# A change to a kernel

A Trainium2 kernel in Tile. Each change is traced through the code before it is run; then its result is given, and at the end why.

## The inputs

From the reference program:

~~~python
D_MODEL = 1024
BATCH = 1
SEQ = 256
DEPTH = 2
CTX_LEN = 256
GRID_W = 64
BRANCH_W = 256
N_BRANCH = 4
CONF_K = 31
SCONV_K = 3
DIFF_HEADS = 4
DIFF_DK = 32
DIFF_DV = 2 * DIFF_DK
RET_HEADS = 4
RET_DK = 32
RET_DV = 2 * RET_DK
RET_CHUNK = 128
Q_BLOCK = 128
ROPE_BASE = 10000.0
N_EXPERTS = 16
N_GROUPS = 4
EXPERTS_PER_GROUP = N_EXPERTS // N_GROUPS
TOP_K = 2
D_FF_EXPERT = 512
MOE_BLOCK = 256
EPS = 1e-6
IN_SPLITS = (2 * BRANCH_W,
             3 * BRANCH_W,
             DIFF_HEADS * 2 * DIFF_DK,
             DIFF_HEADS * 2 * DIFF_DK,
             DIFF_HEADS * DIFF_DV,
             RET_HEADS * RET_DK,
             RET_HEADS * RET_DK,
             RET_HEADS * RET_DV,
             BRANCH_W)
IN_COLS = sum(IN_SPLITS)
kernel_name = 'hybrid_gated_branch_dit_moe'
~~~

The reference program's inputs, by name, type and shape:

~~~text
x: float32 [1, 256, 1024]
c: float32 [1, 1024]
ctx: float32 [1, 256, 1024]
c_ctx: float32 [1024]
w_mod: float32 [2, 1024, 6144]
b_mod: float32 [2, 6144]
g_norm1: float32 [2, 1024]
g_norm2: float32 [2, 1024]
w_in: float32 [2, 1024, 2816]
conv_a_w: float32 [2, 31, 256]
conv_a_b: float32 [2, 256]
conv_a_g: float32 [2, 256]
conv_a_beta: float32 [2, 256]
conv_b_w: float32 [2, 3, 256]
lam_q1: float32 [2, 32]
lam_k1: float32 [2, 32]
lam_q2: float32 [2, 32]
lam_k2: float32 [2, 32]
diff_g: float32 [2, 64]
ret_ld_f: float32 [2, 4]
ret_ld_b: float32 [2, 4]
w_gate: float32 [2, 1024, 4096]
b_gate: float32 [2, 4096]
w_branch: float32 [2, 4, 256, 1024]
w_o: float32 [2, 1024, 1024]
w_router: float32 [1024, 16]
b_router: float32 [16]
w1_e: float32 [2, 16, 1024, 512]
w3_e: float32 [2, 16, 1024, 512]
w2_e: float32 [2, 16, 512, 1024]
g_final: float32 [1024]
~~~

## The kernel

This version passes the check below. Parts that the changes do not touch are left out, as marked.

~~~python
import math
from contextlib import ExitStack, contextmanager
import numpy as np
import concourse.bass as bass
import concourse.tile as tile
from concourse import mybir
from concourse._compat import with_exitstack
F32 = mybir.dt.float32
F32R = mybir.dt.float32r
I32 = mybir.dt.int32
AF = mybir.ActivationFunctionType
OP = mybir.AluOpType
AX = mybir.AxisListType.X
D = 1024
KT = D // 128
SEQ = 256
NTOK = 512
DEPTH = 2
NEXP = 16
EPS = 1e-6
CONV_K = 31
PAD = CONV_K // 2
# ... lines 23 to 28 stand in the diff
                  ("dg", 1), ("bgate", 32), ("ldf", 1), ("ldb", 1), ("ldf4", 4), ("ldb4", 4), ("lam", 128),
                  ("gfin", 8), ("brout", 16), ("wr", 256)):
    PAR[_name] = (_n, _w)
    _n += _w
# ... lines 33 to 35 left out
for _name, _w in (("ident", 128), ("bo64", 128), ("ubef", 128), ("bo2", 2), ("hm", 4), ("rk16", 16), ("rk4", 4),
# ... lines 37 to 44 left out
NDYN = NEXP - NSTAT
SCAP = (128,) * NSTAT
DCAP = ((160, 160, 128, 128, 128, 128, 128, 64, 64, 64, 32, 32, 32, 32),
        (128, 128, 64, 64, 64, 64) + (32,) * 8)
SSTART = tuple(128 * i for i in range(NSTAT))
DSTART = tuple(tuple(sum(SCAP) + sum(c[:r]) for r in range(NDYN)) for c in DCAP)
# ... lines 51 to 57 stand in the diff
         ((2, 0, 128), (3, 0, 128)),
         ((4, 0, 128), (5, 0, 128)),
         ((6, 0, 128), (7, 0, 64), (8, 0, 64))), (
         (("s0", 0, 128), ("s1", 0, 128)),
# ... lines 62 to 64 left out
def slot_of(l, x):
    return SSTART[int(x[1:])] if isinstance(x, str) else DSTART[l][x]
def cap_of(l, x):
    return SCAP[int(x[1:])] if isinstance(x, str) else DCAP[l][x]
@with_exitstack
def trunk_kernel(ctx: ExitStack, tc: tile.TileContext, x_d, c_d, wmod_d, win_d, wgb_d, wo_d, wexp_d, par_d, cst_d,
                 cst2_d, out_d):
    nc = tc.nc
    V, S, G, PE = nc.vector, nc.scalar, nc.gpsimd, nc.tensor
    per = ctx.enter_context(tc.tile_pool(name="per", bufs=1))
    dram = ctx.enter_context(tc.tile_pool(name="dram", bufs=1, space=bass.MemoryType.DRAM))
    psa = ctx.enter_context(tc.tile_pool(name="psa", bufs=2, space=bass.MemoryType.PSUM))
    extra = {"pool": None, "mm": 0, "aux": 0}
    def ptile(tag):
        extra[tag] += 1
        p = extra["pool"] if extra["pool"] is not None and extra[tag] % 2 else psa
        return p.tile([128, 512], F32, name=tag, tag=tag, bufs=2)
    def pmm():
        return ptile("mm")
    def paux():
        return ptile("aux")
    @contextmanager
    def more_psum(name):
        with tc.tile_pool(name=name, bufs=2, space=bass.MemoryType.PSUM, reuse_waits="tile") as p:
# ... lines 89 to 102 left out
    big = ctx.enter_context(tc.tile_pool(name="big", bufs=1))
    xs = dram.tile([128, KT, SEQ], F32, name="xs")
    X = {}
    def load_x(l, chunk):
        X[0] = big.tile([128, KT, NTOK], F32, name="xT", tag="big")
        T = NTOK if l == 0 else SEQ
        src = x_d.rearrange("p (k t) -> p k t", k=KT) if l == 0 else xs
# ... lines 110 to 118 left out
    ident = C("ident")
# ... lines 120 to 126 left out
    S.activation(cexp, cT, AF.Exp, scale=-1.0)
    V.tensor_scalar(cexp, cexp, 1.0, None, op0=OP.add)
# ... lines 129 to 133 left out
    def split(src, hi, lo, scale=None):
# ... lines 135 to 149 left out
        for tt in range(n):
# ... lines 151 to 153 left out
    def row_bcast(r, n):
        bc = paux()
        for tt in range(n):
            PE.matmul(bc[:, tt * 128:(tt + 1) * 128], lhsT=r[:, tt:tt + 1].to_broadcast([128, 128]), rhs=ident,
                      start=True, stop=True)
        return bc
    def token_rstd(ssq, T, denom, pool, c0=0):
        return row_bcast(col_rstd(ssq, c0, T, denom, pool), T // 128)
    def add_sq(ssq, k, c0, T, pool):
        if k == 0:
            S.activation(ssq[:, c0:c0 + T], X[0][:, 0, c0:c0 + T], AF.Square)
        else:
            sq = pool.tile([128, NTOK], F32, name="k2", tag="k2", bufs=7)
            S.activation(sq[:, :T], X[0][:, k, c0:c0 + T], AF.Square)
            V.tensor_add(ssq[:, c0:c0 + T], ssq[:, c0:c0 + T], sq[:, :T])
    def mod_chunk(l, j, raw):
        ps = paux()
        for k in range(KT):
            r = raw()
            nc.sync.dma_start(r, wmod_d[l, j, :, k * 512:(k + 1) * 512])
# ... lines 174 to 180 stand in the diff
            PE.transpose(pt[:, b * 128:(b + 1) * 128], part[:, b * 128:(b + 1) * 128], ident)
        V.tensor_reduce(modr[l][:, 4 * j:4 * j + 4, :],
                        pt.rearrange("p (b g m) -> p b m g", b=4, g=4)[:, :, 0:2, :], axis=AX, op=OP.add)
# ... lines 184 to 189 left out
                                   op0=OP.add, op1=OP.mult)
    per_l = {}
    def expert_raw(l):
# ... lines 193 to 203 stand in the diff
        NS = T // SEQ
        lam_init = 0.8 - 0.6 * math.exp(-0.3 * l)
        with ExitStack() as es:
# ... lines 207 to 212 stand in the diff
                return att.tile(list(shape), dt, name="k8", tag="k8", bufs=2)
            def k4(shape=(128, 1024)):
                return att.tile(list(shape), F32, name="k4", tag="k4", bufs=4)
# ... lines 216 to 219 left out
            def raw():
                return sp.tile([128, 512], F32, name="mraw", tag="mraw", bufs=3)
# ... lines 222 to 224 left out
            def wprep():
                if wseq:
                    src, n = wseq.pop(0)
                    r = sp.tile([128, 1280], F32, name="raw", tag="raw", bufs=4)
                    nc.sync.dma_start(r[:, :n], src)
                    hi = sp.tile([128, 1280], F32R, name="whi", tag="whi", bufs=3)
                    lo = sp.tile([128, 1280], F32R, name="wlo", tag="wlo", bufs=3)
                    split(r[:, :n], hi[:, :n], lo[:, :n])
                    ready.append((hi, lo))
            def wchunk():
                while wseq and len(ready) < 3:
# ... lines 236 to 240 left out
            hH = [hp.tile([128, NTOK], F32R, name="hH", tag="hH", bufs=8) for _ in range(KT)]
            hL = [hp.tile([128, NTOK], F32R, name="hL", tag="hL", bufs=8) for _ in range(KT)]
            A1, sh1 = aff[l][:, 0], modr[l][:, 0:8]
            ssq = k2()
            for c0, n in (((0, NTOK),) if l == 0 else ((0, SEQ), (SEQ, SEQ))):
                for k in range(KT):
                    add_sq(ssq, k, c0, n, wk)
                bc = token_rstd(ssq, n, D, wk, c0)
                for k in range(KT):
# ... lines 250 to 252 left out
                    for s in range(n // SEQ):
                        sl = slice(s * SEQ, (s + 1) * SEQ)
                        st_ = c0 // SEQ + s
                        S.activation(hf[:, sl], t[:, sl], AF.Identity, scale=A1[:, k, st_:st_ + 1],
                                     bias=sh1[:, k, st_:st_ + 1])
                    split(hf[:, :n], hH[k][:, c0:c0 + n], hL[k][:, c0:c0 + n])
            def mm3(ps, w, xh, xl, kts, n, T_):
                hi, lo = w
                N = len(kts)
                for i, (ws, xs) in enumerate(kts):
                    PE.matmul(ps[:, :T_], lhsT=hi[:, ws], rhs=xh(xs), start=(i == 0), stop=False)
# ... lines 264 to 280 stand in the diff
                        hp.tile([128, 2, T], F32R, name="yL", tag="yL", bufs=2))
            Y = {}
            if l == 0:
                def mods():
                    for ll, js in ((0, range(4, 12)), (1, range(12))):
                        for j in js:
                            mod_chunk(ll, j, raw)
                            yield
# ... lines 289 to 291 left out
            def run_mod():
                next(mod_gen, None)
# ... lines 294 to 298 left out
            for c in range(2):
                gt = zchunk(T)
                tg = k2()
                S.activation(tg[:, :T], gt[:, :T], AF.Tanh, scale=0.5)
                a = zchunk(T)
                V.scalar_tensor_tensor(upad[:, c, :, PAD:PAD + SEQ], tg[:, :T].rearrange("p (s t) -> p s t", s=NS), 1.0,
                                       a[:, :T].rearrange("p (s t) -> p s t", s=NS), op0=OP.add, op1=OP.mult)
            def conformer():
                cw, cb, cg, cbeta = (Pm(l, n) for n in ("cw", "cb", "cg", "cbeta"))
                acc = k8(shape=(128, 2, NS, SEQ))
# ... lines 309 to 326 left out
                s0, s1 = k2(), k2()
# ... lines 328 to 349 left out
            def rope(ps, dst, T_):
                z = k2()
                S.activation(z[:, :T_], ps[:, :T_], AF.Copy)
                sh = k2()
                V.stream_shuffle(sh[:, :SEQ], z[:, :SEQ], SWAP)
                G.tensor_mul(sh[:, :SEQ], sh[:, :SEQ], sin)
                V.tensor_mul(dst[:, :SEQ], z[:, :SEQ], cos)
                V.tensor_add(dst[:, :SEQ], dst[:, :SEQ], sh[:, :SEQ])
                if T_ > SEQ:
                    V.tensor_copy(dst[:, SEQ:T_], z[:, SEQ:T_])
            qr = att.tile([128, 2, T], F32, name="qr")
            kr = att.tile([128, 2, NTOK], F32, name="kr")
            for c in range(2):
                rope(zchunk(T), qr[:, c], T)
                run_mod()
            for c in range(2):
                rope(zchunk(NTOK), kr[:, c], NTOK)
                run_mod()
            vt = att.tile([128, 4, 512], F32, name="vt")
            vps = [pmm() for _ in range(4)]
            for j in range(4):
                hi, lo = wchunk()
                for s in range(2):
                    k = 2 * j + s
                    for tt in range(4):
                        tsl = slice(tt * 128, (tt + 1) * 128)
                        wsl = slice(s * 512, (s + 1) * 512)
# ... lines 377 to 383 stand in the diff
                S.activation(vt[:, tt], vps[tt], AF.Copy)
            def block_stats(src, denom_cols, c, st, n):
                for tt in range(n):
                    PE.matmul(st[:, (tt * 2 + c) * 2:(tt * 2 + c) * 2 + 2], lhsT=src[:, tt * 128:(tt + 1) * 128],
                              rhs=C("bo2"), start=True, stop=True)
            def block_bcast(r, c, n):
# ... lines 390 to 392 left out
                bc = paux()
                for tt in range(n):
                    PE.matmul(bc[:, tt * 128:(tt + 1) * 128], lhsT=rw[:, tt].rearrange("p h d -> p (h d)"), rhs=ident,
                              start=True, stop=True)
                return bc
            def retention():
# ... lines 399 to 402 left out
                for h in range(4):
# ... lines 404 to 406 left out
                    S.activation(M[:, h].rearrange("p j i -> p (j i)"), arg, AF.Exp)
# ... lines 408 to 415 left out
                for i in range(2):
                    V.tensor_mul(kd[:, i], rk[:, SEQ:], dec[:, 2 + i])
                    tp = paux()
# ... lines 419 to 476 left out
            def attention():
# ... lines 478 to 492 left out
                for s in range(NS):
# ... lines 494 to 496 left out
                    for c in range(2):
                        po = paux()
                        for hh in range(2):
# ... lines 500 to 505 left out
                            for qt in range(2):
# ... lines 507 to 528 left out
                                tp = paux()
                                for j in range(nkt):
                                    PE.transpose(tp[:, j * 128:(j + 1) * 128], e[:, 0, j * 128:(j + 1) * 128], ident)
                                S.activation(aT[:, :nkt, qt * 128:(qt + 1) * 128],
                                             tp[:, :nk].rearrange("p (j q) -> p j q", j=nkt), AF.Copy)
                                yield
                            for j in range(nkt):
                                PE.matmul(po[64 * hh:64 * hh + 64, :SEQ],
                                          lhsT=vt[:, k0 // 128 + j, 64 * h:64 * h + 64], rhs=aT[:, j],
                                          start=(j == 0), stop=(j == nkt - 1), tile_position=(0, 64 * hh))
                        S.activation(o[:, c, s * SEQ:(s + 1) * SEQ], po[:, :SEQ], AF.Copy)
                        yield
                st = paux()
                for c in range(2):
                    sq = k2()
                    S.activation(sq[:, :T], o[:, c, :T], AF.Square)
# ... lines 545 to 549 left out
                yield
# ... lines 551 to 553 left out
                    V.scalar_tensor_tensor(o[:, c, :T], o[:, c, :T], dg, bc[:, :T], op0=OP.mult, op1=OP.mult)
                    split(o[:, c, :T], Y[2][0][:, c], Y[2][1][:, c])
                yield
# ... lines 557 to 565 stand in the diff
                ps = zchunk(T)
                t = k2()
                S.activation(t[:, :T], ps[:, :T], AF.Tanh, scale=0.5)
                V.scalar_tensor_tensor(rgs[:, c], t[:, :T], 1.0, ps[:, :T], op0=OP.add, op1=OP.mult)
                run_mod()
            side[0].append(retention())
            Y[1] = ys()
            sw = Pm(l, "sw")
            for c in range(2):
                cg = zchunk(T)
                cgs = k2()
                S.activation(cgs[:, :T], cg[:, :T], AF.Copy)
                xv = zchunk(T)
# ... lines 579 to 592 left out
            acc = big.tile([128, KT, T], F32, name="acc", tag="big")
# ... lines 594 to 596 left out
            for bi, br in enumerate(BRANCHES):
                while Y[br] is None:
                    run_side(1)
                if bi == 3:
                    run_side(10 ** 6)
                    att_es.close()
                    rl = es_r.enter_context(tc.tile_pool(name=f"rl{l}", bufs=1, side="right", reuse_waits="tile"))
                    per_l[l] = {"ssq": rl.tile([128, T], F32, name="ssq2"), "lg": rl.tile([128, T], F32, name="lg"),
                                "wr": rl.tile([128, KT, 2, 16], F32, name="wr2"),
                                "lc": rl.tile([128, 2, 16], F32, name="lc"),
                                "raw": es_r.enter_context(tc.tile_pool(name=f"eraw{l}", bufs=1, side="right",
                                                                       reuse_waits="tile"))}
                    prefetch(l)
                for m in range(KT):
                    wg = wchunk()
                    ps = pmm()
                    mm3(ps, wg, lambda k: hH[k][:, :T], lambda k: hL[k][:, :T],
                        [(slice(k * 128, (k + 1) * 128), k) for k in range(KT)], KT, T)
                    pb = pmm()
                    mm3(pb, wg, lambda c: Y[br][0][:, c], lambda c: Y[br][1][:, c],
                        [(slice(1024 + c * 128, 1152 + c * 128), c) for c in range(2)], 2, T)
                    t = k2((128, T))
                    S.activation(t, ps[:, :T], AF.Tanh, scale=0.5, bias=hbg[:, br * 8 + m:br * 8 + m + 1])
                    if bi == 0:
                        V.scalar_tensor_tensor(acc[:, m], t, 1.0, pb[:, :T], op0=OP.add, op1=OP.mult)
                    else:
# ... lines 623 to 629 stand in the diff
                run_mod()
            wr = Pm(l, "wr").rearrange("p (k e) -> p k e", k=KT)
            lcp = paux()
            for s in range(2):
                V.tensor_tensor(per_l[l]["wr"][:, :, s], wr[:, :, :16],
# ... lines 635 to 639 left out
            V.tensor_copy(per_l[l]["lc"][:, :NS], lcp[:, :16 * NS].rearrange("p (s e) -> p s e", s=NS))
            mH = [hp.tile([128, T], F32R, name="hH", tag="hH", bufs=8) for _ in range(KT)]
            mL = [hp.tile([128, T], F32R, name="hL", tag="hL", bufs=8) for _ in range(KT)]
            for k in range(KT):
                split(acc[:, k], mH[k], mL[k], 0.5)
            load_x(l, 1)
            ssq2 = per_l[l]["ssq"]
            plog = paux()
            wr2 = per_l[l]["wr"]
            for m in range(KT):
                w = wchunk()
                ps = pmm()
                mm3(ps, w, lambda k: mH[k], lambda k: mL[k],
                    [(slice(k * 128, (k + 1) * 128), k) for k in range(KT)], KT, T)
                for s in range(NS):
                    sl = slice(s * SEQ, (s + 1) * SEQ)
# ... lines 656 to 662 left out
    def moe(l):
        last = l == DEPTH - 1
        T = SEQ if last else NTOK
        NT = T // 128
        NS = T // SEQ
        OV0 = NSLOT[l]
        batches = BATCH[l]
        with ExitStack() as es:
            if not last:
                es.enter_context(more_psum(f"psm{l}"))
            else:
                pacc = es.enter_context(tc.tile_pool(name="pacc", bufs=1, space=bass.MemoryType.PSUM, reuse_waits="tile"))
            rt = es.enter_context(tc.tile_pool(name=f"rt{l}", bufs=1, reuse_waits="tile"))
            ep = es.enter_context(tc.tile_pool(name=f"ep{l}", bufs=1, reuse_waits="tile"))
            ovi = rt.tile([128, 32], I32, name="ovi")
            eidi = rt.tile([128, NDYN], I32, name="eidi")
# ... lines 679 to 683 left out
            with ExitStack() as es2:
                rp = es2.enter_context(tc.tile_pool(name=f"rp{l}", bufs=1, reuse_waits="tile"))
# ... lines 686 to 751 left out
                key = rp.tile([128, NDYN], F32, name="key")
# ... lines 753 to 804 left out
                ovf = rp.tile([128, 32], F32, name="ovf")
                V.memset(ovf, 0.0)
                V.tensor_reduce(ovf[:, 0:16], ev, axis=AX, op=OP.add)
                V.tensor_scalar(ovf[:, 0:16], ovf[:, 0:16], float(NEXP - 1), None, op0=OP.min)
                V.tensor_copy(ovf[:, 16:17], incl[:, 15:16])
                V.tensor_copy(ovi, ovf)
                for b in range(2):
                    h2 = []
                    for k in range(4 * b, 4 * b + 4):
# ... lines 814 to 816 left out
                        for s in range(NS):
                            S.activation(h[:, s * SEQ:(s + 1) * SEQ], t[:, s * SEQ:(s + 1) * SEQ], AF.Identity,
                                         scale=A2[:, k, s:s + 1], bias=sh2[:, k, s:s + 1])
                        h2.append(h)
                    for tt in range(NT):
                        tp = pmm()
                        for k in range(4):
                            PE.transpose(tp[:, k * 128:(k + 1) * 128], h2[k][:, tt * 128:(tt + 1) * 128], ident)
                        S.activation(hTH[tt][:, b * 512:(b + 1) * 512], tp, AF.Copy)
                        V.tensor_sub(hTL[tt][:, b * 512:(b + 1) * 512], tp,
                                     hTH[tt][:, b * 512:(b + 1) * 512].bitcast(F32))
            wk2 = es.enter_context(tc.tile_pool(name=f"wm{l}", bufs=1, reuse_waits="tile"))
            xin = {}
            comb = {}
# ... lines 831 to 841 stand in the diff
                        V.tensor_scalar(ow[:, tt, :n], sl[:, :n], slf[:, tt, 1:2], w12[:, tt, 1:2], op0=OP.is_equal,
                                        op1=OP.mult)
                        V.tensor_add(ow[:, tt, :n], ow[:, tt, :n], t[:, :n])
                        V.tensor_scalar(oh[:, tt, :n], ow[:, tt, :n], 0.0, None, op0=OP.is_gt)
                    else:
# ... lines 847 to 868 stand in the diff
                per = 512 // n
                for d in range(0, KT, per):
                    ps = paux()
                    for i in range(per):
                        for tt in range(NT):
                            for h, src in ((0, hTH), (1, hTL)):
                                PE.matmul(ps[:, i * n:(i + 1) * n], lhsT=src[tt][:, (d + i) * 128:(d + i + 1) * 128],
                                          rhs=oh[:, tt, :n], start=(tt == 0 and h == 0),
                                          stop=(tt == NT - 1 and h == 1))
                    pv = ps.rearrange("p (i n) -> p i n", i=per)
                    for o, m, t in dst:
                        if len(t) == 2:
                            S.activation(t[0][:, d:d + per], pv[:, :, o:o + m], AF.Copy)
# ... lines 882 to 892 stand in the diff
                        i += 1
                        while i < len(es_) and slot_of(l, es_[i][0]) + es_[i][1] == st + n:
                            n += es_[i][2]
                            i += 1
# ... lines 897 to 917 stand in the diff
                for n in range(2):
# ... lines 919 to 1003 stand in the diff
                else:
                    w = 8 * n
                    for g in range(128 // n):
                        if g % 2:
                            V.tensor_copy(y[:, g * w:(g + 1) * w], ps[n * g:n * g + n, :w])
                        else:
                            S.activation(y[:, g * w:(g + 1) * w], ps[n * g:n * g + n, :w], AF.Copy)
                if x == "ovf":
                    nc.sync.dma_start(ybuf[bass.ds(ovreg[0], 128)], y)
                else:
                    a = slot_of(l, x) + s0
                    nc.sync.dma_start(ybuf[a:a + n], y)
            def put_l1(x, s0, n, ps):
                (w, o), off, u, b = comb[x]
# ... lines 1018 to 1020 left out
                if (b, u) not in ystack:
                    ystack[b, u] = [wk2.tile([128, D], F32, name="ys", tag="ys", bufs=2), 0]
                y = ystack[b, u]
                w_ = 8 * n
                for g in range(128 // n):
                    if g % 2:
                        V.tensor_copy(y[0][off:off + n, g * w_:(g + 1) * w_], ps[n * g:n * g + n, :w_])
                    else:
                        S.activation(y[0][off:off + n, g * w_:(g + 1) * w_], ps[n * g:n * g + n, :w_], AF.Copy)
# ... lines 1030 to 1032 left out
            put = put_l1 if last else put_l0
            ovreg = [None]
            if last:
                acc = [pacc.tile([128, 512], F32, name=f"acc{i}") for i in range(4)]
                zr = wk2.tile([128, 128], F32R, name="zr")
# ... lines 1038 to 1067 stand in the diff
                ovreg[0] = OV0 + it * 128
                def fill(sl):
                    ob = wk2.tile([128, 1], F32, name="ob")
                    V.tensor_copy(ob, C("obase")[:, bass.ds(it, 1)])
# ... lines 1072 to 1087 stand in the diff
                for m in range(KT):
                    V.scalar_tensor_tensor(X[0][:, m, :SEQ], acc[m // 2][:, (m % 2) * 256:(m % 2) * 256 + 256],
                                           modr[l][:, 40 + m, 0:1], X[0][:, m, :SEQ], op0=OP.mult, op1=OP.add)
            else:
# ... lines 1092 to 1098 stand in the diff
                    V.tensor_scalar(g[1], g[1], w12[:, tt, 1:2], None, op0=OP.mult)
                    V.scalar_tensor_tensor(g[0], g[0], w12[:, tt, 0:1], g[1], op0=OP.mult, op1=OP.add)
                    for b in range(2):
                        tp = paux()
                        for k in range(4):
                            PE.transpose(tp[:, k * 128:(k + 1) * 128], g[0][:, (4 * b + k) * 128:(4 * b + k + 1) * 128],
                                         ident)
                        for k in range(4):
                            m = 4 * b + k
                            sl = slice(tt * 128, (tt + 1) * 128)
                            V.scalar_tensor_tensor(X[0][:, m, sl], tp[:, k * 128:(k + 1) * 128],
                                                   modr[l][:, 40 + m, tt // 2:tt // 2 + 1], X[0][:, m, sl], op0=OP.mult,
# ... lines 1111 to 1118 left out
    with ExitStack() as es:
        fp = es.enter_context(tc.tile_pool(name="fin", bufs=1))
# ... lines 1121 to 1134 left out
    def put(name, v):
        o, w = CST[name]
        cst[:, o:o + w] = v
# ... lines 1138 to 1165 left out
    ps = np.broadcast_to(np.stack([t + 1, SEQ - t, SEQ - 1 - t, t]).reshape(1, -1), (128, 1024))
    return cst, np.concatenate([dp, dm, ps], axis=1).astype(f)
def _layout(inp):
# ... lines 1169 to 1192 left out
    w13 = np.concatenate([a["w1_e"].reshape(DEPTH, NEXP, KT, 128, 512), a["w3_e"].reshape(DEPTH, NEXP, KT, 128, 512)],
                         axis=-1)
    wexp = np.concatenate([w13, a["w2_e"].reshape(DEPTH, NEXP, 4, 128, 1024)], axis=2)
    par = np.zeros((DEPTH, 128, NPAR), np.float32)
    def put(name, v):
        o, w_ = PAR[name]
        par[:, :, o:o + w_] = v
# ... lines 1200 to 1238 left out
~~~

## The check

Each version is built for the chip and then run in the instruction-level simulator with its race detector on. The run must end, and the outputs must be finite and agree with the reference within bounds. A version can fail by a data race, a semaphore race, a deadlock, NaN or inf, wrong values, a read of memory that it has not written, or a refusal by the build. The simulator fills memory that was never written with NaN and refuses most reads of bytes that still belong to an earlier tile. Tile gives a tile its slot at its first write; tiles of one tag take their slots in the order in which the code first writes them, while other ready work may be reordered; a deadlock over slots is found when the kernel is built.

## Change 1, to the kernel above

~~~diff
--- before.py
+++ after.py
@@ -23,6 +23,9 @@
 BRANCHES = (1, 0, 2, 3)
 ZCOLS = (256, 0, 384, 128, 1280, 1408, 1536, 1664, None, 2048, 2176, 2560, 2688, 768, 1024, 512, 896, 1152, 640)
 SWAP = [(i + 16) % 32 for i in range(32)]
+ZS = ((2, 2), (2, 1))
+VS = ((2, 2), (2, 2))
+GS = ((2, 4), (2, 2))
 PAR = {}
 _n = 0
 for _name, _w in (("bmod", 48), ("g1", 8), ("g2", 8), ("cw", 62), ("cb", 2), ("cg", 2), ("cbeta", 2), ("sw", 6),
@@ -51,7 +54,17 @@
 NSLOT = tuple(sum(SCAP) + sum(c) for c in DCAP)
 NOVF = (9, 8)
 NRAW = (12, 14)
-ORDER = ("s0", "s1", 0, 13, 1, 12, 2, 11, 3, 10, 4, 9, 5, 8, 6, 7)
+ORDER = (("s0", "s1", 0, 13, 1, 12, 2, 11, 3, 10, 4, 9, 5, 8, 6, 7),
+         ("s0", "s1", 13, 0, 12, 1, 11, 2, 10, 3, 9, 4, 8, 5, 7, 6))
+LEAD = (14, 14)
+def steps_of(l):
+    out, prev = [], None
+    for x in ORDER[l]:
+        out += [(x, k) for k in range(8)]
+        if prev is not None:
+            out += [(prev, k) for k in range(8, 12)]
+        prev = x
+    return out + [(prev, k) for k in range(8, 12)]
 BATCH = ((("s0", 0, 128), ("s1", 0, 128)),
          ((0, 0, 128), (1, 0, 128)),
          ((0, 128, 32), (1, 128, 32), (9, 0, 64), (10, 0, 32), (11, 0, 32), (12, 0, 32), (13, 0, 32)),
@@ -174,7 +187,7 @@
             q = k // 2
             PE.matmul(ps[32 * q:32 * q + 32, :], lhsT=cs[:, k, :], rhs=r, start=(k % 2 == 0), stop=(k % 2 == 1),
                       tile_position=(0, 32 * q))
-        part = modw.tile([128, 512], F32, name="modp", tag="modp", bufs=1)
+        part = modw[0].tile([128, 512], F32, name="modp", tag="modp", bufs=1)
         S.activation(part, ps, AF.Copy)
         pt = paux()
         for b in range(4):
@@ -193,11 +206,13 @@
         return per_l[l]["raw"].tile([128, 1024], F32, name="eraw", tag="eraw", bufs=NRAW[l])
     def prefetch(l):
         per_l[l]["pre"] = []
-        for i in range(NRAW[l]):
+        for x, k in steps_of(l)[:NRAW[l]]:
+            if not isinstance(x, str):
+                break
             r = expert_raw(l)
-            nc.sync.dma_start(r, wexp_d[l, i // 12, i % 12])
+            nc.sync.dma_start(r, wexp_d[l, int(x[1:]), k])
             per_l[l]["pre"].append(r)
-    modw = ctx.enter_context(tc.tile_pool(name="modw", bufs=1))
+    modw = [None]
     def mixers(l, es_r):
         last = l == DEPTH - 1
         T = SEQ if last else NTOK
@@ -207,6 +222,7 @@
             sp = es.enter_context(tc.tile_pool(name=f"strm{l}", bufs=1, reuse_waits="tile"))
             hp = es.enter_context(tc.tile_pool(name=f"h{l}", bufs=1, reuse_waits="tile"))
             wk = es.enter_context(tc.tile_pool(name=f"wk{l}", bufs=1, reuse_waits="tile"))
+            modw[0] = sp
             att_es = ExitStack()
             att = att_es.enter_context(tc.tile_pool(name=f"att{l}", bufs=1, side="right", reuse_waits="tile"))
             def k8(dt=F32, shape=(128, 2048)):
@@ -264,17 +280,20 @@
                     PE.matmul(ps[:, :T_], lhsT=hi[:, ws], rhs=xl(xs), start=False, stop=False)
                     PE.matmul(ps[:, :T_], lhsT=lo[:, ws], rhs=xh(xs), start=False, stop=(i == N - 1))
             side = ([], [])
-            def run_side(n):
-                for q in side:
-                    for _ in range(n):
+            credit = [0, 0]
+            def run_side(*n):
+                for i, q in enumerate(side):
+                    credit[i] += n[i % len(n)]
+                    while credit[i] >= 1:
+                        credit[i] -= 1
                         while q and next(q[0], 1):
                             q.pop(0)
-            def zchunk(T_, n_side=1):
+            def zchunk(T_, n_side=ZS[l]):
                 w = wchunk()
                 ps = pmm()
                 mm3(ps, w, lambda k: hH[k][:, :T_], lambda k: hL[k][:, :T_],
                     [(slice(k * 128, (k + 1) * 128), k) for k in range(KT)], KT, T_)
-                run_side(n_side)
+                run_side(*n_side)
                 return ps
             def ys():
                 return (hp.tile([128, 2, T], F32R, name="yH", tag="yH", bufs=2),
@@ -377,7 +396,7 @@
                         PE.matmul(vps[tt], lhsT=hH[k][:, tsl], rhs=hi[:, wsl], start=(k == 0), stop=False)
                         PE.matmul(vps[tt], lhsT=hH[k][:, tsl], rhs=lo[:, wsl], start=False, stop=False)
                         PE.matmul(vps[tt], lhsT=hL[k][:, tsl], rhs=hi[:, wsl], start=False, stop=(k == KT - 1))
-                run_side(2)
+                run_side(*VS[l])
                 if j % 2:
                     run_mod()
             for tt in range(4):
@@ -557,9 +576,9 @@
             side[0].append(attention())
             rq = att.tile([128, NTOK], F32, name="rq")
             rk = att.tile([128, NTOK], F32, name="rk")
-            rope(zchunk(T, 2), rq, T)
+            rope(zchunk(T), rq, T)
             run_mod()
-            rope(zchunk(NTOK, 2), rk, NTOK)
+            rope(zchunk(NTOK), rk, NTOK)
             run_mod()
             rgs = att.tile([128, 2, T], F32, name="rgs")
             for c in range(2):
@@ -623,7 +642,7 @@
                         pr = k2((128, T))
                         V.scalar_tensor_tensor(pr, t, 1.0, pb[:, :T], op0=OP.add, op1=OP.mult)
                         G.tensor_add(acc[:, m], acc[:, m], pr)
-                    run_side(4 if l == 0 else 3)
+                    run_side(*GS[l])
                     if m % 2:
                         run_mod()
             for _ in range(20):
@@ -831,11 +850,12 @@
             def onehot(fill, n):
                 sl = wk2.tile([128, 256], F32, name="sl", tag="sl", bufs=1)
                 fill(sl)
-                oh = wk2.tile([128, NT, 256], F32R, name="oh", tag="oh", bufs=1)
+                oh = rt.tile([128, NT, 256], F32R, name="oh", tag="oh", bufs=1)
+                ow = None
                 if last:
-                    ow = wk2.tile([128, NT, 256], F32, name="ow", tag="ow", bufs=1)
+                    ow = rt.tile([128, NT, 256], F32, name="ow", tag="ow", bufs=1)
                 for tt in range(NT):
-                    t = wk2.tile([128, 256], F32, name="oht", tag="oht", bufs=2)
+                    t = wk2.tile([128, 256], F32, name="oht", tag="oht", bufs=1)
                     if last:
                         V.tensor_scalar(t[:, :n], sl[:, :n], slf[:, tt, 0:1], w12[:, tt, 0:1], op0=OP.is_equal,
                                         op1=OP.mult)
@@ -847,22 +867,20 @@
                         V.tensor_scalar(t[:, :n], sl[:, :n], slf[:, tt, 0:1], None, op0=OP.is_equal)
                         V.scalar_tensor_tensor(oh[:, tt, :n], sl[:, :n], slf[:, tt, 1:2], t[:, :n], op0=OP.is_equal,
                                                op1=OP.add)
-                units = []
-                if last:
-                    for u in range(n // 128):
-                        tp = paux()
-                        for tt in range(NT):
-                            PE.transpose(tp[:, tt * 128:(tt + 1) * 128], ow[:, tt, u * 128:(u + 1) * 128], ident)
-                        w = wk2.tile([128, 1], F32, name="wsl", tag="wsl", bufs=6)
-                        V.tensor_reduce(w, tp[:, :T], axis=AX, op=OP.add)
-                        o = wk2.tile([128, T], F32R, name="ohs", tag="ohs", bufs=6)
-                        V.tensor_scalar(o, tp[:, :T], 0.0, None, op0=OP.is_gt)
-                        units.append((w, o))
-                return oh, units
+                return oh, ow
+            def unit(ow, u):
+                tp = paux()
+                for tt in range(NT):
+                    PE.transpose(tp[:, tt * 128:(tt + 1) * 128], ow[:, tt, u * 128:(u + 1) * 128], ident)
+                w = wk2.tile([128, 1], F32, name="wsl", tag="wsl", bufs=6)
+                V.tensor_reduce(w, tp[:, :T], axis=AX, op=OP.add)
+                o = wk2.tile([128, T], F32R, name="ohs", tag="ohs", bufs=6)
+                V.tensor_scalar(o, tp[:, :T], 0.0, None, op0=OP.is_gt)
+                return w, o
             def xtiles(full, n):
                 if full:
-                    return (wk2.tile([128, KT, 128], F32R, name="xh", tag="xh", bufs=2),
-                            wk2.tile([128, KT, 128], F32R, name="xl", tag="xl", bufs=2))
+                    return (wk2.tile([128, KT, 128], F32R, name="xh", tag="xh", bufs=2 if last else 3),
+                            wk2.tile([128, KT, 128], F32R, name="xl", tag="xl", bufs=2 if last else 3))
                 return (wk2.tile([128, KT, n], F32, name=f"xf{n}", tag=f"xf{n}",
                                  bufs=(8 if last else 6) if n == 32 else (4 if last else 3)),)
             def gather_x(oh, n, dst):
@@ -882,11 +900,11 @@
                             V.tensor_sub(t[1][:, d:d + per], pv[:, :, o:o + m], t[0][:, d:d + per].bitcast(F32))
                         else:
                             S.activation(t[0][:, d:d + per], pv[:, :, o:o + m], AF.Copy)
+                    yield
             def batch(b):
+                es_ = batches[b]
                 def fill(sl):
-                    o = 0
-                    i = 0
-                    es_ = batches[b]
+                    o = i = 0
                     while i < len(es_):
                         st = slot_of(l, es_[i][0]) + es_[i][1]
                         n = es_[i][2]
@@ -897,21 +915,30 @@
                         G.iota(sl[:, o:o + n], pattern=[[1, n]], base=st, channel_multiplier=0,
                                allow_small_or_imprecise_dtypes=True)
                         o += n
-                oh, units = onehot(fill, 256)
+                oh, ow = onehot(fill, 256)
+                yield
                 dst, o = [], 0
-                for x, s0, n in batches[b]:
+                for x, s0, n in es_:
                     t = xtiles(n == 128, n)
                     xin[x, s0] = t
-                    if last:
-                        comb[x] = (units[o // 128], o % 128, o // 128, b)
                     dst.append((o, n, t))
                     o += n
-                gather_x(oh, 256, dst)
+                yield from gather_x(oh, 256, dst)
+                if last:
+                    us = []
+                    for u in range(2):
+                        us.append(unit(ow, u))
+                        yield
+                    o = 0
+                    for x, s0, n in es_:
+                        comb[x] = (us[o // 128], o % 128, o // 128, b)
+                        o += n
             def wsplit(r):
                 hi = ep.tile([128, 1024], F32R, name="whi", tag="whi", bufs=3)
                 lo = ep.tile([128, 1024], F32R, name="wlo", tag="wlo", bufs=3)
                 split(r, hi, lo)
                 return hi, lo
+            later = []
             def combine(ysrc, w, o):
                 yh = wk2.tile([128, D], F32R, name="yh", tag="yh", bufs=1)
                 yl = wk2.tile([128, D], F32R, name="yl", tag="yl", bufs=1)
@@ -919,85 +946,111 @@
                     sl = slice(n * 512, (n + 1) * 512)
                     S.activation(yh[:, sl], ysrc[n], AF.Copy, scale=w)
                     V.scalar_tensor_tensor(yl[:, sl], ysrc[n], w, yh[:, sl].bitcast(F32), op0=OP.mult, op1=OP.subtract)
-                for d in range(KT):
-                    for t in (yh, yl):
-                        PE.matmul(acc[d // 2][:, (d % 2) * 256:(d % 2) * 256 + 256], lhsT=t[:, d * 128:(d + 1) * 128],
-                                  rhs=o, start=False, stop=False, skip_group_check=True)
+                def mms():
+                    for d in range(KT):
+                        for t in (yh, yl):
+                            PE.matmul(acc[d // 2][:, (d % 2) * 256:(d % 2) * 256 + 256],
+                                      lhsT=t[:, d * 128:(d + 1) * 128], rhs=o, start=False, stop=False,
+                                      skip_group_check=True)
+                later.append(mms)
             ystack = {}
-            def expert(x, get, parts, put):
-                p1 = p3 = None
-                small = None
-                for s0, n in parts:
-                    if n == 128:
-                        p1, p3 = pmm(), pmm()
-                    else:
-                        small = (s0, n, pmm() if p1 is None else paux())
-                for k in range(KT):
-                    r = get(k)
-                    if p1 is not None:
-                        hi, lo = wsplit(r)
-                        xh, xl = xin[x, 0]
-                        for ps, o in ((p1, 0), (p3, 512)):
-                            PE.matmul(ps, lhsT=xh[:, k], rhs=hi[:, o:o + 512], start=(k == 0), stop=False)
-                            PE.matmul(ps, lhsT=xh[:, k], rhs=lo[:, o:o + 512], start=False, stop=False)
-                            PE.matmul(ps, lhsT=xl[:, k], rhs=hi[:, o:o + 512], start=False, stop=(k == KT - 1))
-                    if small is not None:
-                        s0, n, ps = small
+            est = {}
+            def parts_of(x):
+                n = cap_of(l, x)
+                return [(0, n)] if n <= 128 else [(0, 128), (128, n - 128)]
+            def up(x, parts, k, r, hl):
+                if k == 0:
+                    e = est[x] = {}
+                    for s0, n in parts:
+                        if n == 128:
+                            e["p1"], e["p3"] = pmm(), pmm()
+                        else:
+                            e["small"] = (s0, n, pmm() if len(parts) == 1 else paux())
+                e = est[x]
+                if hl is not None:
+                    hi, lo = hl
+                    xh, xl = xin[x, 0]
+                    for ps, o in ((e["p1"], 0), (e["p3"], 512)):
+                        PE.matmul(ps, lhsT=xh[:, k], rhs=hi[:, o:o + 512], start=(k == 0), stop=False)
+                        PE.matmul(ps, lhsT=xh[:, k], rhs=lo[:, o:o + 512], start=False, stop=False)
+                        PE.matmul(ps, lhsT=xl[:, k], rhs=hi[:, o:o + 512], start=False, stop=(k == KT - 1))
+                if "small" in e:
+                    s0, n, ps = e["small"]
+                    w = 8 * n
+                    for g in range(128 // n):
+                        PE.matmul(ps[n * g:n * g + n, :w], lhsT=xin[x, s0][0][:, k], rhs=r[:, g * w:(g + 1) * w],
+                                  start=(k == 0), stop=(k == KT - 1), tile_position=(0, n * g))
+                if k == KT - 1:
+                    if "p1" in e:
+                        u = e["u"] = wk2.tile([128, 512], F32, name="u", tag="u", bufs=3)
+                        S.activation(u, e["p1"], AF.Silu)
+                        V.tensor_mul(u, u, e["p3"])
+                    if "small" in e:
+                        s0, n, ps = e["small"]
                         w = 8 * n
-                        for g in range(128 // n):
-                            PE.matmul(ps[n * g:n * g + n, :w], lhsT=xin[x, s0][0][:, k], rhs=r[:, g * w:(g + 1) * w],
-                                      start=(k == 0), stop=(k == KT - 1), tile_position=(0, n * g))
-                if p1 is not None:
-                    u = wk2.tile([128, 512], F32, name="u", tag="u", bufs=2)
-                    S.activation(u, p1, AF.Silu)
-                    V.tensor_mul(u, u, p3)
+                        us = e["us"] = wk2.tile([64, 512], F32, name="u", tag="u", bufs=3)
+                        S.activation(us[:, :w], ps[0:64, :w], AF.Silu)
+                        V.tensor_mul(us[:, :w], us[:, :w], ps[64:128, :w])
+            def turn(x):
+                e = est[x]
+                if "u" in e:
                     tp = paux()
                     for k in range(4):
-                        PE.transpose(tp[:, k * 128:(k + 1) * 128], u[:, k * 128:(k + 1) * 128], ident)
-                    uh = wk2.tile([128, 4, 128], F32R, name="uh", tag="uh", bufs=2)
-                    ul = wk2.tile([128, 4, 128], F32R, name="ul", tag="ul", bufs=2)
+                        PE.transpose(tp[:, k * 128:(k + 1) * 128], e["u"][:, k * 128:(k + 1) * 128], ident)
+                    uh = e["uh"] = wk2.tile([128, 4, 128], F32R, name="uh", tag="uh", bufs=2)
+                    ul = e["ul"] = wk2.tile([128, 4, 128], F32R, name="ul", tag="ul", bufs=2)
                     S.activation(uh.rearrange("p k t -> p (k t)"), tp, AF.Copy)
                     V.tensor_sub(ul.rearrange("p k t -> p (k t)"), tp, uh.rearrange("p k t -> p (k t)").bitcast(F32))
-                if small is not None:
-                    s0, n, ps = small
+                if "us" in e:
+                    n = e["small"][1]
                     w = 8 * n
-                    us = wk2.tile([64, 512], F32, name="u", tag="u", bufs=2)
-                    S.activation(us[:, :w], ps[0:64, :w], AF.Silu)
-                    V.tensor_mul(us[:, :w], us[:, :w], ps[64:128, :w])
                     tp = paux()
                     for k in range(w // 128):
-                        PE.transpose(tp[:, k * 64:(k + 1) * 64], us[:, k * 128:(k + 1) * 128], ident[0:64, 0:64])
-                    uf = wk2.tile([128, 4, n], F32, name="uf", tag=f"uf{n}", bufs=2)
+                        PE.transpose(tp[:, k * 64:(k + 1) * 64], e["us"][:, k * 128:(k + 1) * 128], ident[0:64, 0:64])
+                    uf = e["uf"] = wk2.tile([128, 4, n], F32, name="uf", tag=f"uf{n}", bufs=2)
                     if n == 64:
                         V.tensor_copy(uf.rearrange("p k t -> p (k t)"), tp[:, :256])
                     else:
                         V.tensor_copy(uf.rearrange("p (h c) t -> p c h t", h=2),
                                       tp[:, :128].rearrange("p (c h t) -> p c h t", c=2, h=2))
-                if p1 is not None:
-                    py = [paux(), paux()]
-                if small is not None:
-                    pys = pmm()
-                for k in range(4):
-                    r = get(8 + k)
-                    if p1 is not None:
-                        hi, lo = wsplit(r)
-                        for n in range(2):
-                            sl = slice(n * 512, (n + 1) * 512)
-                            PE.matmul(py[n], lhsT=uh[:, k], rhs=hi[:, sl], start=(k == 0), stop=False)
-                            PE.matmul(py[n], lhsT=uh[:, k], rhs=lo[:, sl], start=False, stop=False)
-                            PE.matmul(py[n], lhsT=ul[:, k], rhs=hi[:, sl], start=False, stop=(k == 3))
-                    if small is not None:
-                        s0, n, ps = small
-                        w = 8 * n
-                        for g in range(128 // n):
-                            PE.matmul(pys[n * g:n * g + n, :w], lhsT=uf[:, k], rhs=r[:, g * w:(g + 1) * w],
-                                      start=(k == 0), stop=(k == 3), tile_position=(0, n * g))
-                if p1 is not None:
-                    put(x, 0, 128, py)
-                if small is not None:
-                    put(x, small[0], small[1], pys)
+            def down(x, k, r, hl, put):
+                e = est[x]
+                if k == 0:
+                    if "uh" in e:
+                        e["py"] = [paux(), paux()]
+                    if "uf" in e:
+                        e["pys"] = pmm()
+                if hl is not None:
+                    hi, lo = hl
+                    for n in range(2):
+                        sl = slice(n * 512, (n + 1) * 512)
+                        py = e["py"][n]
+                        PE.matmul(py, lhsT=e["uh"][:, k], rhs=hi[:, sl], start=(k == 0), stop=False)
+                        PE.matmul(py, lhsT=e["uh"][:, k], rhs=lo[:, sl], start=False, stop=False)
+                        PE.matmul(py, lhsT=e["ul"][:, k], rhs=hi[:, sl], start=False, stop=(k == 3))
+                if "uf" in e:
+                    s0, n, _ = e["small"]
+                    w = 8 * n
+                    for g in range(128 // n):
+                        PE.matmul(e["pys"][n * g:n * g + n, :w], lhsT=e["uf"][:, k], rhs=r[:, g * w:(g + 1) * w],
+                                  start=(k == 0), stop=(k == 3), tile_position=(0, n * g))
+                if k == 3:
+                    if "py" in e:
+                        put(x, 0, 128, e["py"])
+                    if "pys" in e:
+                        put(x, e["small"][0], e["small"][1], e["pys"])
+            def expert(x, get, parts, put):
+                for k in range(12):
+                    if k == 8:
+                        turn(x)
+                    r = get(k)
+                    hl = wsplit(r) if parts[0][1] == 128 else None
+                    if k < 8:
+                        up(x, parts, k, r, hl)
+                    else:
+                        down(x, k - 8, r, hl, put)
             def put_l0(x, s0, n, ps):
-                y = wk2.tile([n, D], F32, name="y", tag="y", bufs=3)
+                y = wk2.tile([n, D], F32, name="y", tag="y", bufs=2)
                 if n == 128:
                     S.activation(y[:, :512], ps[0], AF.Copy)
                     V.tensor_copy(y[:, 512:], ps[1])
@@ -1038,30 +1091,62 @@
                 V.tensor_scalar(zr, ident, 0.0, None, op0=OP.mult)
                 for i in range(4):
                     PE.matmul(acc[i], lhsT=zr, rhs=hTH[0][:, :512], start=True, stop=False, skip_group_check=True)
-            done = set()
-            def need(x):
-                for b, es_ in enumerate(batches):
-                    if b not in done and any(e[0] == x for e in es_):
-                        done.add(b)
-                        batch(b)
-            for i, x in enumerate(ORDER):
-                need(x)
-                n = cap_of(l, x)
-                parts = [(0, n)] if n <= 128 else [(0, 128), (128, n - 128)]
-                reg = None
-                if not isinstance(x, str):
-                    reg = nc.sync.value_load(eidi[0:1, x:x + 1], min_val=0, max_val=NEXP - 1)
-                def get(j, x=x, reg=reg):
+            steps = steps_of(l)
+            regs = {}
+            fetched = []
+            def fetch():
+                i = len(fetched)
+                if i == len(steps):
+                    return
+                x, k = steps[i]
+                if i < len(per_l[l]["pre"]):
+                    r = per_l[l]["pre"][i]
+                else:
                     if isinstance(x, str):
-                        if 12 * int(x[1:]) + j < len(per_l[l]["pre"]):
-                            return per_l[l]["pre"][12 * int(x[1:]) + j]
-                        src = wexp_d[l, int(x[1:]), j]
+                        src = wexp_d[l, int(x[1:]), k]
                     else:
-                        src = wexp_d[l][bass.ds(reg, 1), j].rearrange("a p f -> (a p) f")
+                        if x not in regs:
+                            regs[x] = nc.sync.value_load(eidi[0:1, x:x + 1], min_val=0, max_val=NEXP - 1)
+                        src = wexp_d[l][bass.ds(regs[x], 1), k].rearrange("a p f -> (a p) f")
                     r = expert_raw(l)
                     nc.sync.dma_start(r, src)
-                    return r
-                expert(x, get, parts, put)
+                fetched.append((r, wsplit(r) if cap_of(l, x) >= 128 else None))
+            first = [min(i for i, (x, k) in enumerate(steps) if any(e[0] == x for e in es_)) for es_ in batches]
+            active = {}
+            def advance(b, n):
+                if b not in active:
+                    active[b] = batch(b)
+                for _ in range(n):
+                    if next(active[b], 1):
+                        return
+            turning = None
+            for t, (x, k) in enumerate(steps):
+                for b, f in enumerate(first):
+                    if t == f:
+                        advance(b, 100)
+                while len(fetched) < min(t + 3, len(steps)):
+                    fetch()
+                r, hl = fetched[t]
+                todo = later[:]
+                later.clear()
+                if k < 8:
+                    up(x, parts_of(x), k, r, hl)
+                else:
+                    down(x, k - 8, r, hl, put)
+                for fn in todo:
+                    fn()
+                if k == 7:
+                    turning = (x, t + (4 if last and t > 7 else 2))
+                if turning and t == turning[1]:
+                    turn(turning[0])
+                    turning = None
+                if not last or k < 8 or cap_of(l, x) < 128:
+                    for b, f in enumerate(first):
+                        if f - LEAD[l] <= t < f:
+                            advance(b, 1)
+            for fn in later:
+                fn()
+            later.clear()
             n_ovf = nc.values_load(ovi[0:1, 16:17], min_val=0, max_val=NOVF[l])
             with tc.For_i(0, n_ovf, 1) as it:
                 eid = nc.sync.value_load(ovi[0:1, bass.ds(it, 1)], min_val=0, max_val=NEXP - 1)
@@ -1072,16 +1157,20 @@
                     G.iota(sl[:, :128], pattern=[[1, 128]], base=OV0, channel_multiplier=0,
                            allow_small_or_imprecise_dtypes=True)
                     V.tensor_scalar(sl[:, :128], sl[:, :128], ob, None, op0=OP.add)
-                oh, units = onehot(fill, 128)
+                oh, ow = onehot(fill, 128)
                 xin["ovf", 0] = xtiles(True, 128)
                 if last:
-                    comb["ovf"] = (units[0], 0, 0, -1)
-                gather_x(oh, 128, [(0, 128, xin["ovf", 0])])
+                    comb["ovf"] = (unit(ow, 0), 0, 0, -1)
+                for _ in gather_x(oh, 128, [(0, 128, xin["ovf", 0])]):
+                    pass
                 def get(j):
                     r = expert_raw(l)
                     nc.sync.dma_start(r, wexp_d[l][bass.ds(eid, 1), j].rearrange("a p f -> (a p) f"))
                     return r
                 expert("ovf", get, [(0, 128)], put)
+                for fn in later:
+                    fn()
+                later.clear()
             if last:
                 for i in range(4):
                     PE.matmul(acc[i], lhsT=zr, rhs=hTH[0][:, :512], start=False, stop=True, skip_group_check=True)
@@ -1092,7 +1181,7 @@
                 for tt in range(NT):
                     g = []
                     for i in range(2):
-                        y = wk2.tile([128, D], F32, name="y", tag="y", bufs=3)
+                        y = wk2.tile([128, D], F32, name="y", tag="y", bufs=2)
                         G.indirect_dma_start(out=y, out_offset=None, in_=ybuf[:, :],
                                              in_offset=bass.IndirectOffsetOnAxis(ap=widx[:, tt, i:i + 1], axis=0))
                         g.append(y)
~~~

### Trace

1. The diff, hunk by hunk.
   - ZS, VS, GS, ORDER, LEAD, `steps_of`: constants and a step list.
   - `modp` moves from pool `modw` to `sp` through `modw[0]`.
   - `prefetch` follows `steps_of`.
   - `run_side` takes credits, and its callers pass tuples.
   - `onehot`: `oh` and `ow` move to `rt`, still `bufs=1`; `oht` drops to 1. `unit` replaces the inline loop.
   - `xtiles`: xh, xl get 3 slots in layer 0.
   - `gather_x` and `batch` become generators.
   - `combine` defers its matmuls to `later`.
   - `expert` is cut into `up`, `turn`, `down`; tag `u` gets 3 slots, `y` 2.
   - The main loop runs over steps, with `fetch`, `advance`, `turning`.
   - The overflow loop drains the generator and `later`.

2. The step list. For s0 it appends 8 ups; for each next expert, 8 ups, then 4 downs of the previous one. Layer 0: s0 up 0-7, s1 up 8-15, s0 down 16-19, expert 0 up 20-27, s1 down 28-31, expert 13 up 32-39. The last expert's four downs come in the `return`. Each expert has 12 steps, 192 in all. The first 12 (layer 0) and 14 (layer 1) steps are all s0 or s1, so `int(x[1:])` is legal and `pre[i]` matches step i. Closed.

3. Do the fetches overrun whi, wlo (3 slots)? `while len(fetched) < min(t + 3, len(steps))` keeps steps t, t+1, t+2 split when t runs. The new tile takes the place of step t-1, whose matmuls were already written. Three slots suffice. Past the prefetched tiles, `r` in eraw lives no longer than that span, and there are at least 12 slots. Closed.

4. `modw[0] = sp` is set in `mixers` before the `run_mod` calls, and `sp` is open until `mixers` ends. The `part` reads are all written inside `mod_chunk`. The writer S.activation precedes the transposes. Closed.

5. `run_side`: `credit[i] += n[i % len(n)]` with a single argument 10 ** 6 serves both queues. `next(q[0], 1)` returns None on a yield, which ends the inner loop, and 1 at the end, which pops. An empty queue burns credit harmlessly. Closed.

6. PSUM held across steps, layer 0. py takes two consecutive `paux` tiles, one from each pool if the extra pool is active. At s0's downs 16-19 both are held; `turn("s1")` at 15+2 = 17 takes one more aux tile. Each pool has 2 slots, so one remains in each. From s1 on, layer 1 puts the turn at t+4, after `down` k=3 has called `put`, and it stops `advance` during 128-token downs. These cases close.

7. Batch leads. `first` is the smallest step index of any expert in the batch. The printed layer-0 batches are b0 = s0, s1; b1 = `((0, 0, 128), (1, 0, 128))`; b2 = `((0, 128, 32), (1, 128, 32), (9, ...) ...)`; then (2,3), (4,5), (6,7,8). Expert 0 stands in b1 and b2, so first[1] = 20 and first[2] = 20. With LEAD 14 both meet `f - LEAD[l] <= t < f` for t = 6 to 19. The loop advances b1, then b2, in every one of these steps.

8. Question: do the two generators share a one-slot tile? `oh = rt.tile([128, NT, 256], F32R, name="oh", tag="oh", bufs=1)`. The first `next` of `batch` runs `onehot` and stops at the `yield` after it.
   - t=6: b1 writes oh1. Then b2 writes oh2, which needs the only slot.
   - t=7: b1 gathers d=0 into aux tile P0 (per = 512 // 256 = 2), reading oh1. b2 gathers d=0 into Q0, reading oh2.
   - t=8: P1, Q1.
   - t=9: P2, Q2.
   - t=10: P3 (d=6), Q3.
   oh1 is last read by the matmuls into P3, written at t=10. oh2 cannot get the slot until those have run.

9. Could the scheduler simply run P1 to P3 first? Other ready work may move forward, so oh2 waiting is not yet a cycle by itself. The aux tag decides it, since tiles of one tag are first written in code order. `ptile` takes the pool by the parity of `extra[tag]`, so with an extra pool the tiles alternate: P0 in pool A, Q0 in B, P1 in A, Q1 in B. That alone would keep the P and Q tiles apart.

10. Does the alternation survive to P3? At t=7, k == 7 sets `turning = (x, t + ... 2)`, so t=9 runs `turn("s0")` before the advances. s0 has 128 tokens, so it draws one aux tile T, in A. Now P2 is in B, Q2 in A, P3 in B, Q3 in A. `up` of s1 draws only `pmm` tiles, so no other aux tile shifts the parity. In pool B the first writes must be Q0, Q1, P2, P3. Should the extra pool not be active (the body of `more_psum` is partly left out), all lie in one tag and Q0 precedes P1, which is stricter still.

11. The cycle, followed out. Q0's first write is a matmul with rhs `oh[:, tt, :n]` from oh2. oh2's first write waits for the slot of oh1. oh1 is released only after the matmuls into P2 and P3. P2 in pool B takes its slot only after Q0 in the same tag has been written. So Q0 waits for P2 and P2 waits for Q0. No order of ready work breaks this; a different starting parity merely exchanges A and B.

12. Could `t == f` with `advance(b, 100)` rescue it? It runs at t=20, after the interleaved advances 6-19 have already been written in that order. It closes nothing.

13. Remaining places, briefly. `uh`, `ul` with 2 slots: s0's pair written at 9 and read through 19, s1's at 17; two alive, enough. `u` is consumed by `turn` well before the next expert's writer. `combine` with yh, yl at one slot: `todo` is emitted in the step after `put`, before the next combine 12 steps later in the ordinary loop. In the overflow loop `later` is drained within the body. `regs[x]` is loaded on sync before its first use. These close.

14. Weighing. The step-11 cycle is fixed by code order in layer 0 and does not depend on timing; it is found when slots are allotted in the build, before any value is computed. No build refusal for operands or space was established from the printed lines. The forecast is a deadlock over the single `oh` slot together with the aux order.

Verdict before the run: it deadlocks (chance of passing: 7 in 100).

### Result

The version deadlocked.

~~~text
DeadlockException: Deadlock detected!
Tile sl_5773 (needed by I-5774, InstIota from kernel.py::915) is waiting for a slot of tag 'sl' (without tag= or offset=, a tile's tag is its name) of pool 'wm0' (bufs=1); all of that tag's slots are held by sl_4846.
Tile oh_4850 (needed by I-4853, InstTensorScalarPtr from kernel.py::868) is waiting for a slot of tag 'oh' (without tag= or offset=, a tile's tag is its name) of pool 'rt0' (bufs=1); all of that tag's slots are held by oh_4833.
Tile oht_4854 (needed by I-4855, InstTensorScalarPtr from kernel.py::867) is waiting for a slot of tag 'oht' (without tag= or offset=, a tile's tag is its name) of pool 'wm0' (bufs=1); all of that tag's slots are held by oht_4851.
Tile whi_5189 (needed by I-5191, InstActivation from kernel.py::149) is waiting for a slot of tag 'whi' (without tag= or offset=, a tile's tag is its name) of pool 'ep0' (bufs=3); all of that tag's slots are held by whi_5148, whi_5160, whi_5175.
Tile eraw_5396 (needed by I-5397, InstDMACopy from kernel.py::1112) is waiting for a slot of tag 'eraw' (without tag= or offset=, a tile's tag is its name) of pool 'eraw0' (bufs=12); all of that tag's slots are held by eraw_5187, eraw_5217, eraw_5229, eraw_5245, eraw_5264, eraw_5280, eraw_5296, eraw_5312, eraw_5328, eraw_5344, eraw_5360, eraw_5382.
If the tiles on a line above must be live at the same time, raise bufs= for their tag or give some of them another tag.
  line 1325, in kernel: r = run_bass_kernel_spmd(build(arrays), [arrays], core_ids=[0])
  line 1319, in build: with tile.TileContext(nc) as tc:
~~~

## Trying a fix

Step 11 already found it: `oh_4850`, held off by `oh_4833` in the one-slot tag `oh` of `rt0`, is the second batch's tile. The waits on `oht_4854`, `sl_5773`, `whi_5189` and `eraw_5396` follow. A repair must finish one batch generator before starting the next.

~~~diff
--- before.py
+++ after.py
@@ -1114,4 +1114,5 @@
             first = [min(i for i, (x, k) in enumerate(steps) if any(e[0] == x for e in es_)) for es_ in batches]
             active = {}
+            done = set()
             def advance(b, n):
                 if b not in active:
@@ -1119,4 +1120,5 @@
                 for _ in range(n):
                     if next(active[b], 1):
+                        done.add(b)
                         return
             turning = None
@@ -1142,7 +1144,7 @@
                     turning = None
                 if not last or k < 8 or cap_of(l, x) < 128:
-                    for b, f in enumerate(first):
-                        if f - LEAD[l] <= t < f:
-                            advance(b, 1)
+                    todo_b = sorted((f, b) for b, f in enumerate(first) if b not in done)
+                    if todo_b and todo_b[0][0] - LEAD[l] <= t < todo_b[0][0]:
+                        advance(todo_b[0][1], 1)
             for fn in later:
                 fn()
~~~

In layer 0 each early batch takes six calls, so batch 1 runs at steps 6 to 11 and batch 2 at 12 to 17, before step 20. Every read of the first `oh` then precedes the second write in code. No tile or slot is added. The remaining risk is a second fault hidden so far in layer 1, whose batches and side work are partly left out; that weighs moderately. Chance of passing: 76 in 100.

The patched version passed the check.

The check passed, which bears out that two live batches over one `oh` slot were the fault; the call counts in layer 0 follow from the printed `yield` lines, and the pass does not test them. The patched version was not run on a chip. The patch cures the fault for the check and gives up only the overlap of two batches with each other. "A repair must finish one batch generator" is too strong: a second `oh` slot in layer 0 would also part `oh1` from `oh2`, if SBUF has room.

## Why change 1 failed

The rule that decides the case is the check's own: tiles of one tag are first written in code order, and a slot comes free only after its tile's last use. Before the change, `need` ran `batch(b)` straight through, so all gathers of one batch stood before the next batch's `onehot`, and one slot was enough. That the aux tag closes the cycle remains likely, since the message names no aux tile.

On a chip. The build stops while the instructions are being ordered, so no program exists and nothing reaches a chip.

The trace in hindsight. Steps 7 to 11 decided it: equal `first` values, one `oh` slot, and aux tiles in alternating order. The spacing of 12 steps in step 13 does not hold at the end of the list: the last two experts' `put` calls fall at steps 187 and 191, only 4 apart, and `todo` still runs between them, at 188.

The parity in steps 9 and 10 rests on the body of `more_psum`, left out, and step 10 covers the other case. Step 13 on `combine` leans on left-out lines of `put_l1`. The result settles the tag `oh`; the pass of the patched version fits the cycle but does not single out its aux half.

To carry over. When straight-line work becomes generators advanced in turn, list which can be live in the same steps and, for each tag, compare the tiles they hold at once with its slots. Then check whether the holder's remaining work needs tiles of a shared tag that the code writes after the waiter's.
